# A change to a kernel

A Trainium2 kernel in raw Bass. Each change is traced through the code before it is run; then its result is given, and at the end why.

## The inputs

From the reference program:

~~~python
D_MODEL = 1024
BATCH = 1
SEQ = 512
DEPTH = 2
N_MIXERS = 2
N_NSA_LAYERS = (DEPTH + N_MIXERS - 1) // N_MIXERS
N_SSD_LAYERS = DEPTH // N_MIXERS
NSA_HEADS = 16
NSA_HEAD_DIM = 64
NSA_KV_GROUPS = 4
NSA_HEADS_PER_GROUP = NSA_HEADS // NSA_KV_GROUPS
COMP_BLOCK = 32
COMP_STRIDE = 16
COMP_HIDDEN = 256
SEL_BLOCK = 64
N_SELECT = 16
N_LOCAL_BLOCKS = 2
WINDOW = 512
N_BRANCHES = 3
WIN_Q_BLOCK = 128
SEL_Q_BLOCK = 16
NSA_Q_DIM = NSA_HEADS * NSA_HEAD_DIM
NSA_KV_DIM = NSA_KV_GROUPS * NSA_HEAD_DIM
NSA_PROJ_DIM = NSA_Q_DIM + 2 * N_BRANCHES * NSA_KV_DIM + NSA_HEADS * N_BRANCHES
SSD_EXPAND = 2
SSD_D_INNER = SSD_EXPAND * D_MODEL
SSD_HEAD_DIM = 64
SSD_HEADS = SSD_D_INNER // SSD_HEAD_DIM
SSD_GROUPS = 4
SSD_STATE = 128
SSD_CONV = 4
SSD_CHUNK = 128
SSD_CONV_DIM = SSD_D_INNER + 2 * SSD_GROUPS * SSD_STATE
SSD_PROJ_DIM = SSD_D_INNER + SSD_CONV_DIM + SSD_HEADS
FFN_HIDDEN = 2816
FFN_CONV = 3
RMS_EPS = 1e-6
NEG_INF = -1e30
SEL_FORCE = 1e9
DEPTH_2 = 1
CHUNK = 64
def setup_inputs(seed=0):
    out = dict(first_inputs(seed))
    for name, value in second_inputs(seed + 1).items():
        if name != "x":
            out[name + "_2"] = value
    return out
def setup_inputs(seed=0):
    import zlib
    import numpy as np
    out = dict(_drawn_inputs(seed))
    spreads = {}
    factors = {'ssd_conv_b': 3.601, 'ssd_d': 3.685, 'ada_b_2': 3.679, 'norm_gains_2': 8.0}
    for name, (base, spread) in spreads.items():
        noise = np.random.default_rng([zlib.crc32(name.encode()), seed]).standard_normal(out[name].shape)
        drawn = base * np.exp(spread * noise) if base else spread * noise
        out[name] = __import__('jax').numpy.asarray(drawn.astype(out[name].dtype))
    for name, factor in factors.items():
        out[name] = (out[name] * factor).astype(out[name].dtype)
    return out
~~~

## The kernel

This version passes the check below. Parts that the changes do not touch are left out, as marked.

~~~python
from contextlib import ExitStack
import numpy as np
import concourse.bass as bass
from concourse import mybir
F32 = mybir.dt.float32
F32R = mybir.dt.float32r
ALU = mybir.AluOpType
ACT = mybir.ActivationFunctionType
AX = mybir.AxisListType
P = 128
S = 512
NT = S // P
# ... lines 13 to 17 left out
HD = 64
NQ = 8
NC = (S - 32) // 16 + 1
SH = 32
# ... lines 22 to 26 left out
QSCALE = HD ** -0.5
# ... lines 28 to 132 left out
def cols_of(half):
    return slice(half * S // 2, (half + 1) * S // 2)
# ... lines 135 to 170 left out
def few(half):
    return slice(0, NT) if half is None else slice(2 * half, 2 * half + 2)
# ... lines 173 to 216 left out
class Chain:
    def __init__(self, eng, sem):
        self.eng, self.sem, self.n, self.off = eng, sem, 0, 0
    def __call__(self, ins):
        ins.then_inc(self.sem, 1)
        self.n += 1
        return self.n + self.off
    def wait(self, value=None):
        self.eng.wait_ge(self.sem, self.n + self.off if value is None else value)
def build(nc, w8, w22, xT, params, heads, w_cmp, w_ada, out):
    with ExitStack() as ctx:
        def sem(name):
            return ctx.enter_context(nc.semaphore(name))
        base = [16512]
        def sb(name, shape, dt=F32, at=None):
            size = 4 * int(np.prod(shape[1:]))
            size = (size + 31) // 32 * 32
            if at is None:
                at = base[0]
                base[0] += size
            assert at + size <= 229344, (name, at + size)
            t = nc.alloc_sbuf_tensor_at(name, shape, dt, offset=at)
            where[name] = at
            return t
# ... lines 241 to 258 left out
        def at(kb):
            return arena + int(kb * 1024)
# ... lines 261 to 282 left out
        w1_k = sb("w1_k", [P, 16, 256], F32, at(83))
        w1_v = sb("w1_v", [P, 16, 256], F32, at(99))
        pbuf = sb("pbuf", [P, 3, 4, S], F32, at(83))
        pt = sb("pt", [P, 2, 4, S], F32, at(107))
        mbig = sb("mbig", [P, S], F32, at(123))
        mcmp = sb("mcmp", [P, NT, NC], F32, at(125))
        gtok = sb("gtok", [P, NT, 48], F32, at(125.5))
        stat = sb("stat", [P, 4, 32], F32, at(126.25))
        kct = sb("kct", [P, 2, NC], F32, at(126.75))
        cstat = sb("cstat", [P, 2, 32], F32, at(127))
        cbias = sb("cbias", [P, 4], F32, at(127.25))
        rowok = sb("rowok", [P, 1], F32, at(127.3125))
        vz = sb("vz", [P, NT, 4, HD], F32, where["sqr"])
        ptc = sb("ptc", [P, 2, 2, P], F32, where["ssum"])
        gt = sb("gt", [P, S], F32, where["tmp"])
        w_gate = sb("w_gate", [P, KD, 64], F32, at(120.25))
        sel2 = sb("sel2", [P, 48], F32, at(122.5))
        hg = sb("hg", [P, 2, 4, 32], F32, where["tmp"] + 2048)
        hv = sb("hv", [P, 2, 4, NT, 32], F32, at(44))
        ada_acc = sb("ada_acc", [P, 2, ADA_SLICE], F32, at(16))
        ada_w = sb("ada_w", [P, ADA_RING, ADA_SLICE], F32, at(22))
        cv = sb("cv", [P, CH, S], F32, at(32))
        zb = sb("zb", [P, NZ, S], F32, at(80))
        yhi = sb("yhi", [P, NZ, S], F32R, at(48))
        ylo = sb("ylo", [P, NZ, S], F32R, at(16))
        xdt = sb("xdt", [P, SH, HD], F32, at(0))
        xdec = sb("xdec", [P, SH, HD], F32, at(8))
        state = sb("state", [P, SH, HD], F32, at(16))
# ... lines 311 to 317 stand in the diff
                sb("xbuf2", [P, S], F32, at(124.25)), sb("xbuf3", [P, S], F32, at(127.25))]
        cum_t = sb("cum_t", [SH, NT, P], F32, at(127.25))
        exp_t = sb("exp_t", [SH, NT, P], F32, at(124.25))
        spad = sb("spad", [P, UP], F32, at(116))
        cacc = sb("cacc", [P, 2, S], F32, at(118.25))
        w_dt = sb("w_dt", [P, KD, SH], F32, at(112))
        dsum = sb("dsum", [P, S], F32, at(114))
        sel4 = sb("sel4", [P, SH], F32, at(125))
        hpar = sb("hpar", [P, 4, SH], F32, at(125.25))
        dtk = sb("dtk", [P, NT, 2, SH], F32, at(126.25))
        acs = sb("acs", [P, 3, NT, SH], F32, at(122.25))
        gst = sb("gst", [P, 3, 4 * NT], F32, at(124))
        dw = sb("dw", [P, 5, NT, SH], F32, at(102))
        cc = sb("cc", [P, KD, S], F32, at(32))
        cy = sb("cy", [P, KD, S], F32, at(48))
        yc_hi = sb("yc_hi", [P, KD, S], F32R, at(64))
        yc_lo = sb("yc_lo", [P, KD, S], F32R, at(80))
        m_conv = sb("m_conv", [P, KD, S], F32, at(96))
        cpad = sb("cpad", [P, UP], F32, at(112))
        cyt = sb("cyt", [P, 2, S], F32, at(115))
        mt = sb("mt", [P, KD, S], F32, at(32))
        t_hi = sb("t_hi", [P, 4, 4, S // 2], F32R, at(48))
        t_f = sb("t_f", [P, 4, 4, S // 2], F32, at(64))
        t_lo = sb("t_lo", [P, 4, 4, S // 2], F32R, at(80))
        m_last = sb("m_last", [P, KD, S], F32, at(80))
        hid_at = [at(96 + 2 * k) for k in range(8)] + [at(64 + 2 * k) for k in range(8)] \
            + [at(32 + 2 * k) for k in range(6)]
        hid_f = [sb(f"hid_f{k}", [P, S], F32, hid_at[k]) for k in range(KF)]
# ... lines 346 to 355 left out
        bank = [ctx.enter_context(nc.psum_tensor(f"bank{k}", [P, 512], F32)) for k in range(8)]
# ... lines 357 to 420 left out
        s_pv = sem("pv_made")
        s_oh = sem("output_quarters_hi")
        s_ol = sem("output_quarters_taken")
        s_ada_w = [sem(f"ada_w_landed{k}") for k in range(ADA_RING)]
        s_ada_k = sem("ada_blocks_summed")
        s_adap = sem("ada_slices_spread")
        s_csil = sem("c_silu")
        s_mod = sem("modulation_kept")
        s_cacc = sem("conv_sums_made")
        s_cv = sem("conv_silu_made")
        s_dt = sem("dt_steps")
        s_dta = sem("dt_act_steps")
        s_dtp = sem("dt_summed_by_token")
        s_dtk = sem("dt_kept")
        s_xtp = sem("x_turned")
        s_xd = sem("x_dt_made")
        s_bt = sem("b_kept")
        s_ac = sem("cumsums_made")
        s_acv = sem("cumsums_kept")
        s_dec = sem("decays_made")
        s_xdec = sem("x_decayed")
        s_cb = sem("cb_made")
        s_cbk = sem("cb_kept")
        s_rows = sem("cumsum_rows_kept")
        s_erows = sem("cumsum_row_exps")
        s_stored = sem("cumsum_rows_stored")
        s_row = [sem(f"cumsum_row_spread{k}") for k in range(4)]
        s_xrow = [sem(f"exp_row_spread{k}") for k in range(4)]
# ... lines 449 to 455 stand in the diff
        s_gq = sem("group_squares_made")
        s_gs = sem("group_sums_made")
        s_gn = sem("group_norm_steps")
        s_gr = sem("group_roots_made")
        s_gb = sem("group_rstd_spread")
        s_yk = sem("y_kept")
        s_st = sem("state_products")
        s_stk = sem("state_kept")
        s_out = sem("out_stored")
        s_tsum = sem("operand_sums_made")
        s_thi = sem("operand_sums_hi")
        s_tlo = sem("operand_sums_lo")
        s_wsum = sem("weight_sums_made")
        s_uhi = sem("pair_units_hi_made")
        s_ulo = sem("pair_units_lo_made")
        s_prod = sem("pair_products_made")
        s_seed = sem("first_products_copied")
        s_u2 = sem("second_sums_kept")
        s_u3 = sem("third_sums_kept")
        s_c22 = sem("corner_tails_added")
        s_c12 = sem("gate_tails_added")
        s_hh = sem("hidden_heads_made")
        def col(name, k=0, rows=P):
            c = COL[name] + k
            return par[0:rows, c:c + 1]
        block = ctx.enter_context(nc.Block())
        def segs(U):
            if U // 2 == 1:
                return xbuf[U][:, :]
# ... lines 485 to 490 stand in the diff
            return bank[4 + n % 2]
        def quarter(x, s):
            t, qt = step_of(s)
            return x[:, t, qt * P:(qt + 1) * P]
        def out_slice(qt):
            return bank[6][:, qt * P:(qt + 1) * P]
        def out_done(eng, s):
            if s % 4 == 3:
                eng.wait_ge(s_xt, XT["NSA_OUT"] + s // 4 + 1)
            else:
                eng.wait_ge(s_ol, 3 * (s // 4) + s % 4 + 1)
        def turn_bank_free(eng, n):
            if n >= 2 and USERS[n - 2] == "turn":
                eng.wait_ge(s_tk, turns_to(n - 1))
            elif n >= 2:
                eng.wait_ge(s_csm, USERS[:n - 1].count("score"))
        def gates_of(t):
            at_ = 24 * (t // 4) + 3 * (t % 4)
            return slice(at_, at_ + 13, 12)
        def psum_ap(t):
            return bank[t][:, :]
        def in_bank(c):
            return bank[IN_RING[c % 6]]
        def out_bank(name, t):
            return OUT_BANKS.get(name, (2, 3, 0, 1, 0, 1, 2, 3))[t]
        def in_ring_left(before, name):
            last = {IN_RING[c % 6]: c for c in range(TILES[before])}
            return [[(s_ev, EV[before] + last[out_bank(name, t)] + 1)] for t in range(8)]
# ... lines 519 to 525 left out
        def hid_hi_last(k, tok):
# ... lines 527 to 534 left out
            if tok == slice(0, S):
# ... lines 536 to 550 left out
        def _(sp):
# ... lines 552 to 577 left out
            def row_of(rows, U):
                return rows[U // 8, 4 * (U % 8):4 * (U % 8) + 4, :].rearrange("h t -> (h t)")\
                    .unsqueeze(0).to_broadcast([P, S])
# ... lines 581 to 607 left out
            for g in range(RAWS, TOTAL):
                load(g)
                if g == START["SSD_IN"] + 8:
                    sp.wait_ge(s_pe, START["SSD_IN"])
                    sp.dma_start(hpar[:, 0:2, :].rearrange("p a h -> p (a h)"), heads.to_broadcast([P, 2 * SH]))\
# ... lines 613 to 639 left out
        def _(pool):
# ... lines 641 to 648 left out
            chain(pool.memset(usum[:, :], 1.0))
            chain.wait()
            chain(pool.affine_select(out=usum[:, :], in_=usum[:, :], compare_op=ALU.is_ge, fill=0.0,
# ... lines 652 to 662 left out
            def add_update(name, half, js=range(KD)):
                for j in js:
                    pool.wait_ge(s_add, RES[name] + KD * half + j + 1)
                    hs = cols_of(half)
                    pool.tensor_tensor(h[:, j, hs], tmp[:, j % 2, hs], h[:, j, hs], ALU.add).then_inc(s_h, 1)
            pool.wait_ge(s_sq, 1)
            pool.memset(vz[:, :, :, :], 0.0).then_inc(s_vz, 1)
            for name in ("NSA_OUT", "DOWN1"):
                add_update(name, HEAD)
                add_update(name, TAIL)
            def weight_sums(name):
                for n in range(PAIRS[name]):
                    gate = PAIR0[name] + 2 * n
                    a1, a2 = raw[RAW_OF[gate]], raw[RAW_OF[gate + 1]]
                    s2, s1, s3, s4 = (wsum[:, k, :] for k in range(4))
                    for g in (gate, gate + 1):
                        pool.wait_ge(s_raw[RAW_OF[g]], 16 * (RAW_NTH[g] + 1))
                    if n:
                        pool.wait_ge(s_ulo, unit_made(name, n - 1, "S21"))
                    pool.tensor_tensor(s1, a2[:, 0:S], a2[:, S:2 * S], ALU.add).then_inc(s_wsum, 1)
                    pool.wait_ge(s_wsum, sums_done(name, n, 1))
                    pool.tensor_tensor(s2, s1, a1[:, 0:S], ALU.subtract).then_inc(s_wsum, 1)
                    if n:
                        pool.wait_ge(s_ulo, unit_made(name, n - 1, "S34"))
                    pool.tensor_tensor(s3, a1[:, 0:S], a2[:, 0:S], ALU.subtract).then_inc(s_wsum, 1)
                    pool.wait_ge(s_wsum, sums_done(name, n, 2))
                    pool.tensor_tensor(s4, a1[:, S:2 * S], s2, ALU.subtract).then_inc(s_wsum, 1)
            def decay_state(G):
                c, hs = G // 4, slice(8 * (G % 4), 8 * (G % 4) + 8)
                pool.wait_ge(s_y, 2 * G + 2)
                pool.wait_ge(s_stk, G - 4 + 1)
                pool.tensor_tensor(state[:, hs, :], state[:, hs, :],
# ... lines 695 to 706 stand in the diff
                c, g = G // 4, G % 4
                for U in (2 * G, 2 * G + 1) if c else ():
                    pool.wait_ge(s_xrow[U % 4], 16 * ((U - 8) // 4 + 1))
                    b = xbuf[U % 4][:, :].rearrange("p (a l) -> p a l", a=4)
                    pool.tensor_tensor(b, b, cv[:, 4 + g, c * P:(c + 1) * P].unsqueeze(1).to_broadcast([P, 4, P]),
                                       ALU.mult).then_inc(s_cx, 1)
                if G < 4 * (NT - 1):
                    decay_x(G)
                if 4 <= G - 1 < 4 * (NT - 1):
                    decay_state(G - 1)
            for name in ("SSD_OUT", "DOWN2", "CONV_OUT"):
                add_update(name, HEAD)
                add_update(name, TAIL)
            weight_sums("UP3")
            add_update("DOWN3", HEAD)
            add_update("DOWN3", TAIL, range(0, KD, 2))
        @block.tensor
        def _(pe):
            def token_sums(to, src, half, first, last):
                for t in tiles_of(half):
                    mm = pe.matmul(to[:, t:t + 1], src[:, t * P:(t + 1) * P], ones[:, 0:1],
                                   start=first and t == tiles_of(half)[0], stop=last, skip_group_check=True)
                return mm
            def sums_before(q):
                pe.wait_ge(s_sq, SUMMED[q, None])
                if q:
                    pe.wait_ge(s_sqrt, NORM[q, None] - 1)
                token_sums(stat_ps, ssum, None, True, True).then_inc(s_stat, 1)
# ... lines 735 to 746 left out
            def spread(q, half):
                pe.wait_ge(s_rt, NORM[q, half])
                for t in tiles_of(half):
                    mm = pe.matmul(bc_bank(q)[:, t * P:(t + 1) * P], rt[:, t:t + 1].to_broadcast([P, P]), ident[:, :],
# ... lines 751 to 764 left out
            def product(bk, g, kb, k, last, hi, lo, tok=slice(0, S), split=False):
                w = g % SLOTS
                cols = slice(kb * P, (kb + 1) * P)
# ... lines 768 to 772 left out
            def pair_product(name, n, what, role):
# ... lines 774 to 778 left out
                for kb in range(4):
                    cols = slice((k0 + at_ + kb) * P, (k0 + at_ + kb + 1) * P)
# ... lines 781 to 817 left out
            def dt_tile(bk):
                for kb in range(KD):
                    cg = slice(SH * (kb % 4), SH * (kb % 4) + SH)
# ... lines 821 to 864 left out
            def project_out(name, hi, lo, q, freed, skip=0, only=None, ada=None, between=(), in_tail=()):
# ... lines 866 to 875 left out
                def block_of(t, p, kb, tok=slice(0, S)):
# ... lines 877 to 968 left out
            for c in range(V_FIRST, V_FIRST + 4):
                pe.wait_ge(s_lo, c + 1)
                w = c % SLOTS
                for kk in range(2):
                    k = 2 * (c - V_FIRST) + kk
                    cols = slice(kk * S, (kk + 1) * S)
                    for t in range(NT):
                        tk = slice(t * P, (t + 1) * P)
# ... lines 977 to 997 left out
            for kb in range(KD):
                cg = slice(64 * (kb % 2), 64 * (kb % 2) + 64)
# ... lines 1000 to 1006 left out
            for g in range(4):
                for hh in range(2):
                    mm = pe.matmul(bank[4][(g % 2) * HD:(g % 2 + 1) * HD, (g // 2) * NC:(g // 2 + 1) * NC],
# ... lines 1010 to 1014 left out
            for g in range(4):
                for hh in range(2):
                    mm = pe.matmul(bank[5][:, g * HD:(g + 1) * HD],
# ... lines 1018 to 1029 left out
            def scores(s):
# ... lines 1031 to 1034 left out
                for r in range(2):
                    for a in range(2):
                        rows, g = slice(a * HD, (a + 1) * HD), 2 * r + a
# ... lines 1038 to 1041 left out
            def compressed_scores(t):
# ... lines 1043 to 1045 left out
                for qt in range(NT):
                    for a in range(2):
                        rows = slice(a * HD, (a + 1) * HD)
# ... lines 1049 to 1069 left out
            def pv(s):
# ... lines 1071 to 1074 left out
                for r in range(2):
                    for kb in range(qt + 1):
                        for a in range(2):
                            g = 2 * j + a
                            pe.matmul(out_slice(qt)[a * HD:(a + 1) * HD, :],
                                      vtok[:, kb, r * 256 + g * HD:r * 256 + (g + 1) * HD],
                                      pt[:, s % 2, 2 * r + a, kb * P:(kb + 1) * P], start=r == 0 and kb == 0,
                                      stop=False, skip_group_check=True)
                for a in range(2):
                    mm = pe.matmul(out_slice(qt)[a * HD:(a + 1) * HD, :], vz[:, qt, 2 * j + a, :],
# ... lines 1085 to 1130 left out
            def cumulate_rows():
                pe.wait_ge(s_dtk, 1)
                for c in range(NT):
                    mm = pe.matmul(bank[5][0:SH, c * P:(c + 1) * P], dtk[:, c, 1, :], usum[:, :],
                                   start=True, stop=True)
                mm.then_inc(s_ac, 1)
            def cumulate():
                pe.wait_ge(s_rows, 1)
                for c in range(NT):
                    pe.transpose(bank[5][:, c * SH:(c + 1) * SH], cum_t[:, c, :], ident[0:SH, 0:SH])
                    mm = pe.matmul(bank[5][:, (NT + c) * SH:(NT + c + 1) * SH], ones[:, :], dtk[:, c, 1, :],
                                   start=True, stop=True)
                mm.then_inc(s_ac, 1)
            modulated_kept = [[(s_mod, ADA_HALF)] if b == 6 else left
                              for b, left in zip(IN_RING, out_banks_left("DOWN1"))]
            def turn_b(c):
                if c:
                    pe.wait_ge(s_bt, c)
                for g in range(4):
                    mm = pe.transpose(bank[1][:, g * P:(g + 1) * P], cv[:, g, c * P:(c + 1) * P], ident[:, :])
                mm.then_inc(s_xtp, 1)
            def turn_x(G):
                c, g = G // 4, G % 4
                if G >= 2:
                    pe.wait_ge(s_xd, G - 1)
                for k in range(4):
                    mm = pe.transpose(turned_x(G)[:, k * P:(k + 1) * P],
                                      cv[:, 8 + 4 * g + k, c * P:(c + 1) * P], ident[:, :])
                mm.then_inc(s_xtp, 1)
            def products_cb(G):
                c, g = G // 4, G % 4
                tok = slice(c * P, (c + 1) * P)
                if G:
                    pe.wait_ge(s_cbk, G)
                pe.matmul(bank[6][:, 0:P], cv[:, g, tok], cv[:, 4 + g, tok], start=True, stop=True)\
                    .then_inc(s_cb, 1)
            def outputs(G):
                c, g = G // 4, G % 4
                pe.wait_ge(s_xd, G + 1)
                if G >= 2:
                    pe.wait_ge(s_yk, G - 1)
                for v in range(2):
                    U = 2 * G + v
                    pe.wait_ge(s_w, U + 1)
                    if c:
                        pe.wait_ge(s_cx, U - 8 + 1)
                        pe.wait_ge(s_stk, 4 * (c - 1) + g + 1)
                    for k in range(4):
                        hd = 8 * g + 4 * v + k
                        o = y_bank(G)[(hd % 2) * HD:(hd % 2 + 1) * HD, (hd // 2 % 4) * P:(hd // 2 % 4 + 1) * P]
                        mm = pe.matmul(o, xdt[:, hd, :], segs(U)[:, k * P:(k + 1) * P],
                                       start=True, stop=c == 0, skip_group_check=True)
                        if c:
                            mm = pe.matmul(o, state[:, hd, :], xbuf[U % 4][:, k * P:(k + 1) * P],
                                           start=False, stop=True, skip_group_check=True)
                    mm.then_inc(s_y, 1)
# ... lines 1187 to 1194 stand in the diff
                pe.matmul(bank[7][:, :], btoks[c % 2][:, g, :],
                          xdec[:, 8 * g:8 * g + 8, :].rearrange("p h d -> p (h d)"),
                          start=True, stop=True).then_inc(s_st, 1)
            def group_sums(G):
                c, g = G // 4, G % 4
                pe.wait_ge(s_gq, G + 1)
                for r in range(4):
                    mm = pe.matmul(stat_ps[:, 4 * g + c:4 * g + c + 1], tmp[:, 1, r * P:(r + 1) * P], ones[:, 0:1],
                                   start=r == 0, stop=r == 3)
                mm.then_inc(s_gs, 1)
            def spread_group(g):
                for t in range(NT):
                    mm = pe.matmul(bank[g % 2][:, t * P:(t + 1) * P],
                                   gst[:, 2, 4 * g + t:4 * g + t + 1].to_broadcast([P, P]), ident[:, :],
                                   start=True, stop=True)
                mm.then_inc(s_gb, 1)
            def spread_ready(g):
                pe.wait_ge(s_gn, g + 1)
                if g >= 2:
                    pe.wait_ge(s_hid, KF + 4 * (g - 1))
                spread_group(g)
            def scan_ahead():
                pe.wait_ge(s_cv, 24)
                pe.wait_ge(s_ev, EV["SSD_IN"] + 39)
                turn_b(0)
                turn_x(0)
                products_cb(0)
                turn_x(1)
# ... lines 1223 to 1242 left out
            pe.wait_ge(s_xd, 4 * NT)
# ... lines 1244 to 1277 left out
        def _(act):
            chain = Chain(act, s_act)
            def weight_hi(g):
# ... lines 1281 to 1283 left out
                if g in (GATE_PANEL, DT_PANEL):
                    act.activation(small[:, 14:15], par[:, 0:1], ACT.Copy).then_inc(s_hi, 1)
# ... lines 1286 to 1293 left out
                act.activation(whi[g % SLOTS][:, 0:n], raw[RAW_OF[g]][:, 0:n], ACT.Copy).then_inc(s_hi, 1)
            def stats_root(q, half=None):
                act.wait_ge(s_stat, NORM[q, half])
                act.activation(root[:, few(half)], stat_bank(q, half)[:, few(half)], ACT.Sqrt, scale=1.0 / D,
                               bias=eps).then_inc(s_sqrt, 1)
            def stats_keep(q):
                act.wait_ge(s_bc, NORM[q, None])
                act.activation(rstd_b[:, :], bc_ps[:, :], ACT.Copy).then_inc(s_rb, 1)
# ... lines 1302 to 1305 left out
            def project_out(name, m, q):
# ... lines 1307 to 1309 left out
                for g in range(START[name], held_panel(name, TILES[name] - HELD)):
                    t, p = PLACE[g]
                    if p == last_part(name):
                        act.wait_ge(s_pe, made(g))
                        act.activation(m[:, t, :], bank[out_bank(name, t)][:, :], ACT.Copy).then_inc(s_m, 1)
# ... lines 1315 to 1322 left out
            def take(name, m, t, half):
                return act.activation(m[:, t, cols_of(half)], bank[out_bank(name, t)][:, cols_of(half)], ACT.Copy)
# ... lines 1325 to 1335 left out
            def plain_seam(before, m, q, gain, added):
                def operand(half, js):
                    for j in js:
                        act.wait_ge(s_h, RES[before] + KD * half + j + 1)
                        act.activation(xhi[:, j, cols_of(half)], h[:, j, cols_of(half)], ACT.Copy, scale=gain(j))\
# ... lines 1341 to 1357 left out
            def ffn_up(name, layer, hidden_before, q):
                st, ev = START[name], EV[name]
                def first_tap(c):
                    k = layer * 44 + c
                    act.wait_ge(s_ev, ev + c + 1)
                    act.activation(tmp[:, c % 2, :], upad[:, c % 2, 2:2 + S], ACT.Identity,
                                   scale=col("ffn_w", 3 * k + 2), bias=col("ffn_b", k)).then_inc(s_tap, 1)
                def post(c):
# ... lines 1366 to 1369 left out
                    else:
                        act.wait_ge(s_hid, hidden_before + t + 1)
                        act.activation(hid_hi[:, t, :], hid[:, :], ACT.Copy).then_inc(s_xh, 1)
# ... lines 1373 to 1388 left out
            chain(act.activation(small[:, 29:30], small[:, 30:31], ACT.Copy))
# ... lines 1390 to 1393 left out
            act.activation(whi[0][:, 0:half], raw[0][:, 0:half], ACT.Copy).then_inc(s_first_hi, 1)
            act.wait_ge(s_gain, 16)
            for j in range(KD):
                act.wait_ge(s_x[j], 16)
                act.activation(xhi[:, j, :], h[:, j, :], ACT.Copy, scale=col("gains", j)).then_inc(s_xh, 1)
                if j == 1:
                    act.wait_ge(s_raw[0], 16)
                    act.activation(whi[0][:, half:D], raw[0][:, half:D], ACT.Copy).then_inc(s_hi, 1)
# ... lines 1402 to 1409 left out
            act.activation(csil[:, 0:1], csil[:, 0:1], ACT.Copy).then_inc(s_csil, 1)
# ... lines 1411 to 1418 left out
            for kv, dup in enumerate((dk, dv)):
                act.wait_ge(s_pos, 2 * kv + 2)
                act.wait_ge(s_ev, taken(2 * kv + 1))
                for half in range(2):
                    for a in range(2):
                        act.dma_start(dup[half * HD:(half + 1) * HD, a:a + 3:2, :],
                                      stg[a * HD:(a + 1) * HD, 2 * kv:2 * kv + 2, half, :]).then_inc(s_dup[kv], 16)
            for c in range(V_FIRST, GATES):
                weight_hi(c + SLOTS)
            def gelu(kv):
                act.wait_ge(s_cbias, kv + 1)
                for hh in range(2):
                    src = bank[kv][:, hh * 132:(hh + 1) * 132].rearrange("p (g c) -> p g c", c=33)[:, :, 0:32]
                    if kv:
                        dst, src = hv[:, hh, :, :, :], src.unsqueeze(2).to_broadcast([P, 4, NT, 32])
# ... lines 1434 to 1447 left out
            def exps(s, heads_):
                n, b = (step_of(s)[1] + 1) * P, s % 4
                act.wait_ge(s_nb, 1 + s)
                for g in heads_:
                    act.activation(pbuf[:, s % 3, g, 0:n], pbuf[:, s % 3, g, 0:n], ACT.Exp, scale=QSCALE,
                                   bias=stat[:, b, 4 + g:5 + g], accum_out=stat[:, b, 8 + g:9 + g])\
                        .then_inc(s_e, 1)
            def compressed_exps(t):
                act.wait_ge(s_cd, t + 1)
                p = pcmp[:, t % 2, :, :, 0:NC].rearrange("p a q c -> p (a q) c")
                act.activation(p, p, ACT.Exp, scale=QSCALE).then_inc(s_ce, 1)
            def keep_turned(s):
# ... lines 1460 to 1462 left out
                for u, gs in enumerate(turned_units(s)):
                    at_ = TURN_AT[s] + u
                    act.wait_ge(s_T, turns_to(at_ + 1))
                    act.activation(pt[:, s % 2, gs[0]:gs[-1] + 1, 0:n],
                                   turn_bank(at_)[:, 0:len(gs) * n].rearrange("p (g n) -> p g n", n=n), ACT.Copy)\
                        .then_inc(s_tk, 1)
                if s % 4 == 0:
# ... lines 1470 to 1473 left out
                    act.activation(ptc[:, t % 2, :, :].rearrange("p a q -> p (a q)"), turn_bank(at_)[:, 0:2 * P],
                                   ACT.Copy).then_inc(s_tk, 1)
            def out_hi(s):
                act.wait_ge(s_pv, s + 1)
                act.activation(quarter(o_hi, s), out_slice(step_of(s)[1]), ACT.Copy)\
# ... lines 1479 to 1500 left out
            def ssd_tap(c):
# ... lines 1502 to 1504 left out
                act.activation(cacc[:, c % 2, :], spad[:, 3:3 + S], ACT.Identity,
                               scale=col("ssd_w", 4 * c + 3), bias=col("ssd_b", c)).then_inc(s_tap, 1)
# ... lines 1507 to 1514 left out
            def softplus(part):
                if part == 0:
# ... lines 1517 to 1519 left out
                    act.activation(dw[:, 1, :, :], dw[:, 1, :, :], ACT.Exp, scale=-1.0).then_inc(s_dta, 1)
# ... lines 1521 to 1524 left out
            def segment_exps(G):
# ... lines 1526 to 1530 left out
                for U in (2 * G, 2 * G + 1):
# ... lines 1532 to 1536 left out
                    for k in range(4):
                        hd = 4 * (U % 8) + k
                        ins = act.activation(segs(U)[:, k * P:(k + 1) * P], rowb[U % 4][:, k * P:(k + 1) * P],
                                             ACT.Relu, scale=-1.0, bias=acs[:, 0, c, hd:hd + 1])
                    ins.then_inc(s_rl, 1)
                for U in (2 * G, 2 * G + 1):
                    act.wait_ge(s_rl, U + 1)
                    act.activation(segs(U), segs(U), ACT.Exp, scale=-1.0).then_inc(s_ee, 1)
            def keep_b(c):
                act.wait_ge(s_xtp, 5 * c + 1)
                if c >= 2:
                    act.wait_ge(s_st, 4 * (c - 1))
                act.activation(btoks[c % 2][:, :, :].rearrange("p g n -> p (g n)"), bank[1][:, :], ACT.Copy)\
                    .then_inc(s_bt, 1)
            def first_exps():
                act.wait_ge(s_acv, 1)
                act.activation(exp_t[:, :, :], cum_t[:, :, :], ACT.Exp).then_inc(s_erows, 1)
                segment_exps(0)
                weight_hi(st + 39 + SLOTS)
                act.activation(acs[:, 1:3, :, :], acs[:, 1:3, :, :], ACT.Exp).then_inc(s_dec, 1)
                segment_exps(1)
                keep_b(0)
                segment_exps(2)
            weight_hi(st + SLOTS + 1)
            stats_root(Q_SSD_PRE)
            weight_hi(st + SLOTS + 2)
            stats_keep(Q_SSD_PRE)
            ssd_tap(0)
            for c in range(1, 41):
                if c == 2:
                    weight_hi(st + c + 1 + SLOTS)
                if 3 < c < 39:
                    weight_hi(st + c + SLOTS)
                if c < DT_AT:
                    ssd_tap(c)
                    ssd_silu(c - 1)
                elif c == DT_AT:
                    ssd_silu(c - 1)
                else:
                    ssd_silu(c)
# ... lines 1577 to 1590 stand in the diff
                if G:
                    act.wait_ge(s_gs, G)
                act.activation(tmp[:, 1, :].rearrange("p (r l) -> p r l", r=4),
                               zb[:, 4 * g:4 * g + 4, c * P:(c + 1) * P], ACT.Square).then_inc(s_gq, 1)
            def group_roots(g):
                act.wait_ge(s_gs, 4 * (NT - 1) + g + 1)
                act.activation(gst[:, 1, 4 * g:4 * g + 4], stat_ps[:, 4 * g:4 * g + 4], ACT.Sqrt,
                               scale=1.0 / (4 * P), bias=eps).then_inc(s_gr, 1)
            for G in range(4 * NT):
# ... lines 1600 to 1607 stand in the diff
                if g == 2 and c + 1 < NT - 1:
                    keep_b(c + 1)
                if G == 4 * NT - 1:
                    group_roots(1)
                if G >= 1:
                    group_square(G - 1)
            for j in range(NZ):
                if j == 2:
                    group_roots(2)
                if j == 4:
                    group_square(4 * NT - 1)
                if j == 6:
                    group_roots(3)
                if j == 8:
                    weight_hi(st + 40 + SLOTS)
                act.wait_ge(s_hid, KF + j + 1)
                act.activation(yhi[:, j, :], zb[:, j, :], ACT.Copy).then_inc(s_xh, 1)
            project_out("SSD_OUT", m_x, Q_SSD_POST)
            plain_seam("SSD_OUT", m_x, Q_SSD_POST, lambda j: col("gains", 48 + j), 3 * (KD - 1))
            ffn_up("UP2", 1, KF + NZ, Q_F2_PRE)
            project_out("DOWN2", m_x, Q_F2_POST)
            def shifted_seam(before, name, m, post, q, shift, scaled_x):
                def squares(half, js):
                    for j in js:
                        act.wait_ge(s_h, RES[before] + KD * half + j + 1)
                        if j >= 2:
                            act.wait_ge(s_pq, PQ_AT[q, half] + j - 1)
                        act.activation(sqr[:, j % 2, cols_of(half)], h[:, j, cols_of(half)], ACT.Square)\
# ... lines 1636 to 1662 left out
            for c in range(24):
                weight_hi(st + c + SLOTS)
                if c >= 16:
                    act.wait_ge(s_hid, MADE["CONV_IN"] + 2 * KD + c - 16 + 1)
                    act.activation(yc_hi[:, c - 16, :], cyt[:, c % 2, :], ACT.Copy).then_inc(s_xh, 1)
# ... lines 1668 to 1670 left out
            def unit_hi(name, n, unit):
# ... lines 1672 to 1674 left out
                w, cols = slot_of(name, place), slice(k0 * P, (k0 + nb) * P)
# ... lines 1676 to 1686 left out
                act.activation(whi[w][:, cols], src, ACT.Copy).then_inc(s_uhi, 1)
            def sums_hi(t):
                act.wait_ge(s_tsum, (1, 5, 9, 13)[t])
                act.activation(t_hi[:, t, :, :], t_f[:, t, :, :], ACT.Copy).then_inc(s_thi, 1)
            def hidden_hi(k):
                act.wait_ge(s_hid, base_t + k + 1)
                hid_hi_free(act, k)
                act.activation(hid_hi_last(k, slice(0, S)), hid_f[k][:, :].rearrange("p (a n) -> p a n", a=2),
                               ACT.Copy).then_inc(s_xh, 1)
# ... lines 1696 to 1707 left out
            def seed(n):
# ... lines 1709 to 1713 left out
                act.activation(half_of(pair_bank(n, "Y")), half_of(pair_bank(n, "X")), ACT.Copy).then_inc(s_seed, 1)
            def keep_u2(n):
# ... lines 1716 to 1718 left out
                act.activation(u2[:, n % 2, :], half_of(pair_bank(n, "Y")), ACT.Copy).then_inc(s_u2, 1)
            def keep_u3(n):
# ... lines 1721 to 1723 left out
                act.activation(u3[:, :], half_of(pair_bank(n, "Y")), ACT.Copy).then_inc(s_u3, 1)
# ... lines 1725 to 1776 left out
        def _(dve):
            chain = Chain(dve, s_dve)
            def weight_lo(g):
# ... lines 1780 to 1782 left out
                if g in (GATE_PANEL, DT_PANEL):
                    to, gain0 = (w_gate, 0) if g == GATE_PANEL else (w_dt, 32)
                    dve.wait_ge(s_raw[RAW_OF[g]], 16 * (RAW_NTH[g] + 1))
                    dve.tensor_tensor(to[:, :, :], raw[RAW_OF[g]][:, 0:n].rearrange("p (k f) -> p k f", k=KD),
                                      par[:, COL["gains"] + gain0:COL["gains"] + gain0 + KD].unsqueeze(2)
                                      .to_broadcast([P, KD, n // KD]), ALU.mult).then_inc(s_lo, 1)
# ... lines 1789 to 1797 left out
            def operand_lo(name, j, gain, half=HEAD, tok=slice(0, S)):
# ... lines 1799 to 1893 left out
            def add_square(m, t, half, last):
                tok = slice(0, S) if half is None else cols_of(half)
# ... lines 1896 to 1902 left out
                ins = dve.tensor_tensor(ssum[:, tok], ssum[:, tok], tmp[:, 0, tok], ALU.add)
                if last:
                    ins.then_inc(s_sq, 1)
                else:
                    chain(ins)
# ... lines 1908 to 1923 left out
            def ffn_up(name, layer, xt_at, tile_at, q):
# ... lines 1925 to 1934 left out
                def convolve(c):
# ... lines 1936 to 1942 left out
                    ins = dve.scalar_tensor_tensor(out=tmp[:, v, :], in0=upad[:, v, 0:S],
                                                   scalar=col("ffn_w", 3 * k),
                                                   in1=tmp[:, v, :], op0=ALU.mult, op1=ALU.add)
                    if v == 0:
                        ins.then_inc(s_cg, 1)
                        if c:
                            lo_of(c - 2)
                    else:
                        chain(ins)
# ... lines 1952 to 2021 left out
            for t in range(NT):
                ins = dve.tensor_scalar(vtok[:, t, :], bank[4 + t][:, :], rt[:, t:t + 1], None, ALU.mult)
            ins.then_inc(s_v, 1)
# ... lines 2025 to 2037 left out
            for qt in range(NT):
                rows = slice(32 * qt, 32 * qt + NC)
                ins = dve.tensor_copy(vz[rows, qt, :, :].rearrange("p g d -> p (g d)"), bank[5][rows, 0:4 * HD])
            ins.then_inc(s_kv, 1)
# ... lines 2042 to 2071 left out
            def compressed_masked(t):
# ... lines 2073 to 2085 left out
                dve.tensor_tensor(p, p, cstat[:, b, 0:8].unsqueeze(2).to_broadcast([P, 8, NC]), ALU.subtract)\
                    .then_inc(s_cd, 1)
            def compressed_scaled(t):
# ... lines 2089 to 2099 left out
                dve.tensor_tensor(p, p, cstat[:, b, 24:32].unsqueeze(2).to_broadcast([P, 8, NC]), ALU.mult)\
# ... lines 2101 to 2150 left out
            def ssd_convolve(c):
                dve.wait_ge(s_tap, 44 + c + 1)
                for tap in (2, 1, 0):
                    ins = dve.scalar_tensor_tensor(
                        out=cacc[:, c % 2, :], in0=spad[:, tap:tap + S], scalar=col("ssd_w", 4 * c + tap),
                        in1=cacc[:, c % 2, :], op0=ALU.mult, op1=ALU.add)
                    if tap:
                        chain(ins)
                        chain.wait()
                    else:
                        ins.then_inc(s_cacc, 1)
                dve.wait_ge(s_cacc, c + 1)
            def softplus(part):
                if part == 0:
                    dve.wait_ge(s_dtp, 1)
                    dve.tensor_tensor(dw[:, 0, :, :], bank[5][:, 0:NT * SH].rearrange("p (t h) -> p t h", t=NT),
                                      hpar[:, 0, :].unsqueeze(1).to_broadcast([P, NT, SH]), ALU.add).then_inc(s_dt, 1)
                elif part == 1:
                    dve.wait_ge(s_dta, 3)
                    dve.tensor_scalar(dw[:, 2, :, :], dw[:, 1, :, :], 1.0, None, ALU.add).then_inc(s_dt, 1)
                    dve.wait_ge(s_dt, 2)
                    chain(dve.tensor_scalar(dw[:, 4, :, :], dw[:, 2, :, :], 1.0, 1e-30, ALU.subtract, ALU.max))
                elif part == 2:
                    chain.wait()
                    chain(dve.reciprocal(dw[:, 4, :, :], dw[:, 4, :, :]))
                    chain.wait()
                    dve.tensor_tensor(dw[:, 4, :, :], dw[:, 4, :, :], dw[:, 1, :, :], ALU.mult).then_inc(s_dt, 1)
                else:
                    dve.wait_ge(s_dt, 3)
                    dve.wait_ge(s_dta, 4)
                    chain(dve.tensor_tensor(dw[:, 3, :, :], dw[:, 3, :, :], dw[:, 4, :, :], ALU.mult))
                    chain(dve.tensor_scalar(dw[:, 2, :, :], dw[:, 2, :, :], 1.0, None, ALU.is_equal))
                    chain.wait()
                    dve.tensor_tensor(dw[:, 2, :, :], dw[:, 2, :, :], dw[:, 1, :, :], ALU.mult).then_inc(s_dt, 1)
                    dve.wait_ge(s_dt, 4)
                    dve.tensor_tensor(dw[:, 3, :, :], dw[:, 3, :, :], dw[:, 2, :, :], ALU.add).then_inc(s_dt, 1)
                    dve.wait_ge(s_dt, 5)
                    dve.scalar_tensor_tensor(out=dtk[:, :, 0, :], in0=dw[:, 0, :, :], scalar=0.0, in1=dw[:, 3, :, :],
                                             op0=ALU.max, op1=ALU.add).then_inc(s_dt, 1)
                    dve.tensor_scalar(hpar[:, 3, :], hpar[:, 2, :], -1.0, None, ALU.mult).then_inc(s_dt, 1)
                    dve.wait_ge(s_dt, 7)
                    dve.tensor_tensor(dtk[:, :, 1, :], dtk[:, :, 0, :],
                                      hpar[:, 3, :].unsqueeze(1).to_broadcast([P, NT, SH]), ALU.mult).then_inc(s_dtk, 1)
            def x_dt(G):
                c, k = G // 4, G % 4
                dve.wait_ge(s_xtp, G + 1 + min(c + 1, NT - 1))
# ... lines 2197 to 2217 stand in the diff
                tok = slice(c * P, (c + 1) * P)
                dve.wait_ge(s_y, 2 * G + 2)
                for r in range(4):
                    x_ = cv[:, 8 + 4 * g + r, tok]
                    chain(dve.scalar_tensor_tensor(
                        out=x_, in0=x_, scalar=col("dskip", 4 * g + r), in1=y_bank(G)[:, r * P:(r + 1) * P],
                        op0=ALU.mult, op1=ALU.add))
                chain.wait()
                dve.tensor_tensor(zb[:, 4 * g:4 * g + 4, tok], zb[:, 4 * g:4 * g + 4, tok],
                                  cv[:, 8 + 4 * g:12 + 4 * g, tok], ALU.mult).then_inc(s_yk, 1)
            def keep_state(G):
                c, g = G // 4, G % 4
                dve.wait_ge(s_st, G + 1)
                hs = slice(8 * g, 8 * g + 8)
                pr = bank[7][:, :].rearrange("p (h d) -> p h d", h=8)
                if c == 0:
                    dve.tensor_copy(state[:, hs, :], pr).then_inc(s_stk, 1)
                else:
                    dve.wait_ge(s_sm, G - 4 + 1)
                    dve.tensor_tensor(state[:, hs, :], state[:, hs, :], pr, ALU.add).then_inc(s_stk, 1)
            weight_lo(st + SLOTS + 1)
            stats(Q_SSD_PRE)
            weight_lo(st + SLOTS + 2)
            dve.wait_ge(s_rb, KEPT[Q_SSD_PRE])
            for c in range(41):
                if c == DT_AT + 12:
                    dve.wait_ge(s_ac, 1)
                    dve.tensor_copy(cum_t[:, :, :].rearrange("h c t -> h (c t)"), bank[5][0:SH, :])\
                        .then_inc(s_rows, 1)
                if c == DT_AT + 14:
                    dve.wait_ge(s_ac, 2)
                    sums = bank[5][:, 0:2 * NT * SH].rearrange("p (a c h) -> p a c h", a=2, c=NT)
                    chain(dve.tensor_copy(acs[:, 0, :, :], sums[:, 0, :, :]))
                    chain(dve.tensor_copy(acs[:, 2, :, :], sums[:, 1, :, :]))
                    chain.wait()
                    dve.tensor_tensor(acs[:, 1, :, :], acs[:, 2, :, :], acs[:, 0, :, :], ALU.subtract)\
# ... lines 2254 to 2278 left out
            def inverse_roots(g):
                cols = slice(4 * g, 4 * g + 4)
# ... lines 2281 to 2439 left out
            def unit_lo(name, n, unit):
# ... lines 2441 to 2443 left out
                w, cols = slot_of(name, place), slice(k0 * P, (k0 + nb) * P)
# ... lines 2445 to 2451 left out
            def hidden_lo(k):
                dve.wait_ge(s_xh, XT["DOWN3"] + 1 + k)
                dve.tensor_tensor(hid_l[k][:, :].rearrange("p (a n) -> p a n", a=2),
                                  hid_f[k][:, :].rearrange("p (a n) -> p a n", a=2),
                                  hid_hi_last(k, slice(0, S)).bitcast(F32), ALU.subtract).then_inc(s_xt, 1)
# ... lines 2457 to 2552 left out
def pack(inputs):
# ... lines 2554 to 2570 left out
    q = w[:, :D].reshape(D, 2, 2, 4, HD).transpose(0, 1, 3, 2, 4).reshape(D, D)
# ... lines 2572 to 2574 left out
    nsa_out = v["nsa_w_out"][0].reshape(2, 2, 4, HD, D).transpose(0, 2, 1, 3, 4).reshape(D, D)
# ... lines 2576 to 2598 left out
    par = np.concatenate(
# ... lines 2600 to 2603 left out
        + [cols(np.repeat(v["ssd_d"][0], HD)), cols(v["ssd_norm_w"][0]), cols(v["c_2"][0]), cols(v["ada_b_2"][0]),
           v["nsa_cmp_w2"][0].reshape(2, 2, P, HD).transpose(2, 0, 1, 3).reshape(P, 256),
           taps(v["conv_w_2"][0], KD),
           np.concatenate([v["nsa_cmp_pos"][0].reshape(2, 2, 8, 2, HD).transpose(4, 0, 3, 2, 1).reshape(HD, 64)] * 2)], 1)
# ... lines 2608 to 2625 left out
~~~

## The check

Each version is built for the chip and then run in the instruction-level simulator with its race detector on. The run must end, and the outputs must be finite and agree with the reference within bounds. A version can fail by a data race, a semaphore race, a deadlock, NaN or inf, wrong values, a read of memory that it has not written, or a refusal by the build. The simulator fills memory that was never written with NaN and refuses most reads of bytes that still belong to an earlier tile.

## Change 1, to the kernel above

~~~diff
--- before.py
+++ after.py
@@ -311,7 +311,6 @@
         btoks = [sb("btok0", [P, 4, P], F32, where["tmp"]), sb("btok1", [P, 4, P], F32, at(24))]
         ebuf = sb("ebuf", [P, 2, S], F32, at(26))
         usum = sb("usum", [P, P], F32, at(129.25))
-        cbuf = [sb("cbuf0", [P, P], F32, at(129.75)), sb("cbuf1", [P, P], F32, at(31))]
         rowb = [sb("row0", [P, S], F32, at(112)), sb("row1", [P, S], F32, at(114)),
                 sb("row2", [P, S], F32, at(116)), sb("row3", [P, S], F32, where["ssum"])]
         xbuf = [sb("xbuf0", [P, S], F32, at(118.25)), sb("xbuf1", [P, S], F32, at(120.25)),
@@ -449,7 +448,6 @@
         s_sm = sem("states_decayed")
         s_rl = sem("segments_clamped")
         s_ee = sem("segment_exps")
-        s_xda = sem("first_heads_decayed")
         s_w = sem("ssd_weights_made")
         s_cx = sem("c_scaled")
         s_y = sem("y_made")
@@ -485,6 +483,8 @@
             return (ebuf if U // 2 % 2 == 0 and U >= 2 else sqr)[:, U % 2, :]
         def y_bank(G):
             return bank[3 - G % 2]
+        def masked_cb(G):
+            return bank[6][:, (1 + G % 2) * P:(2 + G % 2) * P]
         def turned_x(G):
             return bank[(4, 0)[G % 2]]
         def turn_bank(n):
@@ -695,12 +695,12 @@
                                    acs[:, 2, c, hs].unsqueeze(2).to_broadcast([P, 8, HD]),
                                    ALU.mult).then_inc(s_sm, 1)
             def decay_x(G):
-                c, hs = G // 4, slice(8 * (G % 4) + (4 if G >= 4 else 0), 8 * (G % 4) + 8)
+                c, hs = G // 4, slice(8 * (G % 4), 8 * (G % 4) + 8)
                 pool.wait_ge(s_xd, G + 1)
                 if c:
                     pool.wait_ge(s_st, G - 4 + 1)
                 pool.tensor_tensor(xdec[:, hs, :], xdt[:, hs, :],
-                                   acs[:, 1, c, hs].unsqueeze(2).to_broadcast([P, 4 if c else 8, HD]),
+                                   acs[:, 1, c, hs].unsqueeze(2).to_broadcast([P, 8, HD]),
                                    ALU.mult).then_inc(s_xdec, 1)
             pool.wait_ge(s_dec, 1)
             for G in range(4 * NT):
@@ -1187,8 +1187,6 @@
             def states(G):
                 c, g = G // 4, G % 4
                 pe.wait_ge(s_xdec, G + 1)
-                if c:
-                    pe.wait_ge(s_xda, G - 4 + 1)
                 pe.wait_ge(s_bt, c + 1)
                 if G:
                     pe.wait_ge(s_stk, G)
@@ -1577,14 +1575,6 @@
                     softplus(c - DT_AT - 3)
                     if c == 38:
                         first_exps()
-            def decay_x(G):
-                c, g = G // 4, G % 4
-                act.wait_ge(s_dec, 1)
-                act.wait_ge(s_xd, G + 1)
-                act.wait_ge(s_st, G - 4 + 1)
-                for hd in range(8 * g, 8 * g + 4):
-                    ins = act.activation(xdec[:, hd, :], xdt[:, hd, :], ACT.Copy, scale=acs[:, 1, c, hd:hd + 1])
-                ins.then_inc(s_xda, 1)
             def group_square(G):
                 c, g = G // 4, G % 4
                 act.wait_ge(s_yk, G + 1)
@@ -1600,8 +1590,6 @@
                 c, g = G // 4, G % 4
                 if 3 <= G + 1 < 4 * NT:
                     segment_exps(G + 1)
-                if 4 <= G + 1 < 4 * (NT - 1):
-                    decay_x(G + 1)
                 if G == 4 * NT - 2:
                     act.activation(small[:, 13:14], small[:, 12:13], ACT.Sqrt)
                     group_roots(0)
@@ -2197,21 +2185,19 @@
                 if c:
                     dve.wait_ge(s_y, 2 * (G - 4) + 2)
                     dve.wait_ge(s_xdec, G - 4 + 1)
-                    if c > 1:
-                        dve.wait_ge(s_xda, G - 8 + 1)
                 dve.tensor_tensor(xdt[:, 8 * k:8 * k + 8, :], turned_x(G)[:, :].rearrange("p (h d) -> p h d", h=8),
                                   dtk[:, c, 0, 8 * k:8 * k + 8].unsqueeze(2).to_broadcast([P, 8, HD]),
                                   ALU.mult).then_inc(s_xd, 1)
             def causal_cb(G):
                 dve.wait_ge(s_cb, G + 1)
-                dve.tensor_tensor(cbuf[G % 2][:, :], bank[6][:, 0:P], usum[:, :], ALU.mult).then_inc(s_cbk, 1)
+                dve.tensor_tensor(masked_cb(G), bank[6][:, 0:P], usum[:, :], ALU.mult).then_inc(s_cbk, 1)
             def weights(G):
                 dve.wait_ge(s_cbk, G + 1)
                 for v in range(2):
                     U = 2 * G + v
                     dve.wait_ge(s_ee, U + 1)
                     b = segs(U).rearrange("p (a l) -> p a l", a=4)
-                    dve.tensor_tensor(b, b, cbuf[G % 2][:, :].unsqueeze(1).to_broadcast([P, 4, P]), ALU.mult)\
+                    dve.tensor_tensor(b, b, masked_cb(G).unsqueeze(1).to_broadcast([P, 4, P]), ALU.mult)\
                         .then_inc(s_w, 1)
             def gated(G):
                 c, g = G // 4, G % 4
~~~

### Trace

1. The diff, hunk by hunk.
- Hunk 1 removes the SBUF tiles `cbuf0`, `cbuf1`.
- Hunk 2 removes the semaphore `s_xda`.
- Hunk 3 adds `masked_cb(G)`, a [128, 128] fp32 slice of PSUM `bank[6]`.
- Hunk 4 widens GpSimd's `decay_x` to 8 heads of `xdec` for every G.
- Hunk 5 removes PE's wait on `s_xda` in `states`.
- Hunks 6 and 7 remove ScalarE's `decay_x` and its call, with its waits on `s_dec`, `s_xd`, `s_st`.
- Hunk 8 removes VectorE's wait on `s_xda` in `x_dt`; `causal_cb` now writes `masked_cb(G)`, and `weights` reads it.

2. Hunks 1 and 2. The tiles had fixed `at=` addresses, so no other tile moves. Every printed use of `cbuf` and `s_xda` is in the diff and is removed. No dangling name shows in the printed lines.

3. Columns of `bank[6]`. `masked_cb(G)` is `bank[6][:, (1 + G % 2) * P:(2 + G % 2) * P]`. G=0 gives 128:256, G=1 gives 256:384, G=8 gives 128:256, G=15 gives 256:384. All lie inside 512 columns. PE's `products_cb` writes `bank[6][:, 0:P]`. The addresses are disjoint, but all three regions are in one bank and span all 128 partitions, so all four quadrants.

4. Are the new operands legal? `causal_cb` is `dve.tensor_tensor(masked_cb(G), bank[6][:, 0:P], usum[:, :], ALU.mult)`: one PSUM input, one SBUF input, an fp32 PSUM output. `weights` is `dve.tensor_tensor(b, b, masked_cb(G)...)`, where `b` comes from `segs(U)`, which is `xbuf`, `ebuf` or `sqr`. `xbuf` and `ebuf` are SBUF by their `sb` lines. `sqr` is an SBUF address through `where["sqr"]`. The Trainium skill, "PSUM — Partial Sum Buffer", lets VectorE write 4-byte types to PSUM and take one tensor input from it. Both instructions fit those rules.

5. Who writes `masked_cb(G)` before its first read? `causal_cb(G)` writes it and increments `s_cbk` to G+1. `weights(G)` begins with `dve.wait_ge(s_cbk, G + 1)`. For G=0 it waits for 1, for G=15 for 16. The read follows a completed write of the same columns. `start=True` of the next `products_cb` clears written-bits of the bank and leaves the data. No matmul accumulates on these columns, so the values stay intact. The earlier user of columns 128:384 is `out_slice` in the attention stage. Its calls are left out; it wrote the same tensor name.

6. Is PE's write into `bank[6]` kept apart from the new VectorE reads of that bank? The PE side is:
`if G: pe.wait_ge(s_cbk, G)` and then `pe.matmul(bank[6][:, 0:P], ...)`.
So `products_cb(G + 1)` is released when `s_cbk` reaches G+1, which is the completion of `causal_cb(G)`. That is the same value that releases `weights(G)`.
- G=0: `s_cbk` = 1 frees the matmul of `products_cb(1)` into 0:128, and the two reads of 128:256 for U=0 and U=1.
- G=7: `s_cbk` = 8 frees `products_cb(8)` and the reads of 256:384 for U=14 and U=15.
- G=14: `s_cbk` = 15 frees `products_cb(15)` and the reads of 128:256 for U=28 and U=29.
- G=15 has no later product.
Before the change `weights` read SBUF only. The sole VectorE access to `bank[6]` was `causal_cb`, and `s_cbk` covered it. After the change the bank has two more readers per G, and these increment `s_w`. `products_cb` has no wait on `s_w`. `weights` waits on `s_cbk` and `s_ee` and has no wait on `s_cb`.

7. Can call order supply the edge? The PE and VectorE call loops are left out, so both arrangements are tested against the printed functions.
- PE may issue `outputs(G)`, with `pe.wait_ge(s_w, U + 1)` up to 2G+2, before `products_cb(G + 1)`. Then the wait on `s_cbk` in `products_cb` would be redundant, because `s_w` = 2G+2 already implies `causal_cb(G)`. Two `cbuf` slots would also have no use.
- VectorE may run one ahead: `causal_cb(G + 1)`, with `dve.wait_ge(s_cb, G + 2)`, before `weights(G)`. The two slots point to this order. Then `weights(G)` is after `products_cb(G + 1)`. But `causal_cb(G + 1)` raises `s_cbk` to G+2, which frees `products_cb(G + 2)` while `weights(G)` still reads the bank. With G=0, `s_cbk` = 2 frees `products_cb(2)` against the reads for U=0 and U=1. That pair is closed if `outputs(0)` stands before `products_cb(2)` on PE.
The printed lines hold no wait that ties a `products_cb` to the `weights` reads. The page cited in step 4 states that a TensorE write and a VectorE read in the same bank and quadrant collide even at disjoint columns, and that the guard must be by bank. On the printed lines the pair is unordered: a PSUM bank conflict on `bank[6]`, from the first chunk on.

8. Hunk 4, GpSimd's wider `decay_x`. G=0 gives heads 0:8, as before. G=4 gives 0:8 where it had 4:8. G=11, the last call under `G < 4 * (NT - 1)`, gives 24:32. The broadcast `[P, 8, HD]` matches. `xdt` is covered by `pool.wait_ge(s_xd, G + 1)` and `acs[:, 1]` by `pool.wait_ge(s_dec, 1)`. The overwrite of `xdec` is covered by `pool.wait_ge(s_st, G - 4 + 1)`, which is 1 at G=4 and 8 at G=11. These are the three waits that ScalarE's copy carried. All operands are SBUF.

9. Hunks 5 and 8, the removed `s_xda` waits. `states(G)` keeps `pe.wait_ge(s_xdec, G + 1)`, which now covers all 8 heads: 5 at G=4, 12 at G=11. `x_dt(G)` keeps `dve.wait_ge(s_xdec, G - 4 + 1)`. At G=8 it waits for 5, the end of `decay_x(4)`, the only remaining non-PE reader of those `xdt` heads. At G=15 it waits for 12, and GpSimd makes exactly 12 increments. Both orders hold and no wait goes unmet.

10. Hunks 6 and 7: did later ScalarE work lean on the removed waits? `keep_b(c)` has its own `s_xtp` and `s_st` waits. `group_square` has `s_yk` and `s_gs`. `group_roots` has `s_gs`. `segment_exps` rewrites `segs(U)`, and its first waits are left out. The removed `act.wait_ge(s_dec, 1)` ordered ScalarE's own exp of `acs[:, 1:3]` against its read of `acs[:, 1]`, and that read is gone. `segment_exps` reads `acs[:, 0]`. No lost order appears in the printed lines.

11. Weighing. The move of the decay to GpSimd keeps its waits. The new operands are legal, the masked values are written before they are read, and no count leads to a hang. The fault that remains is the one of steps 6 and 7: `weights` now reads `bank[6]` while the next `products_cb` may write another part of the same bank, gated only by `s_cbk`. The call loops are not printed, and a PE order with `outputs(G)` ahead of each such product would close it. On the printed lines the forecast is a data race reported as a PSUM bank conflict, early in the scan.

Verdict before the run: it fails with a data race (chance of passing: 22 in 100).

### Result

The version failed with a data race.

~~~text
PsumBankConflict: PSUM bank conflict (core 0): PE WRITE(bank6) and the earlier DVE READ(bank6) both use PSUM bank 6, partitions 0-31, and nothing orders them: the earlier instruction is DVE instruction #1271 and engine PE is only synchronized with DVE instructions through #1269.
Prior Instruction I-20408 : DVE TensorTensor wait:S[segment_exps]>=2 out=[dt.float32@sqr_63_set+512:[[1024, 128], [1, 512]]] in=[dt.float32@sqr_63_set+512:[[1024, 128], [1, 512]], dt.float32@bank6_set+128:[[512, 128], [0, 4], [1, 128]]] op=AluOpType.mult  update:S[ssd_weights_made]++1
Current Instruction I-7570 :  PE Matmult wait:S[cb_kept]>=1 out=[dt.float32@bank6_set:[[512, 128], [1, 128]]] in=[dt.float32@cv_112_set+2560:[[12288, 128], [1, 128]], dt.float32@cv_112_set+512:[[12288, 128], [1, 128]]] start_tensor_calc=True stop_tensor_calc=True tile_size=(128, 128) tile_position=(0, 0)  update:S[cb_made]++1
~~~

## Trying a fix

Step 6 found this fault. The matmul waiting for `cb_kept` at 1 is `products_cb(1)`; DVE #1271, waiting for `segment_exps` at 2, is U=1 of `weights(0)`. PE is synchronized only through #1269. `products_cb(G)` must also wait until `s_w` reaches 2G.

~~~diff
--- before.py
+++ after.py
@@ -1163,4 +1163,5 @@
                 if G:
                     pe.wait_ge(s_cbk, G)
+                    pe.wait_ge(s_w, 2 * G)
                 pe.matmul(bank[6][:, 0:P], cv[:, g, tok], cv[:, 4 + g, tok], start=True, stop=True)\
                     .then_inc(s_cb, 1)
~~~

At G=1 the wait for 2 covers both reads of `weights(0)`; at G=15 the wait for 30 covers U=29. The failed run had DVE issue those first reads before `products_cb(1)`, so `causal_cb(1)` stands behind them and that product cannot deadlock. The risk is a later left-out call order in which `weights(G - 1)` sits behind PE work queued after `products_cb(G)`. A regular look-ahead of one makes that unlikely. Chance of passing: 82 in 100.

The patched version passed the check.

The run confirms that PE's wait for `s_w` at 2G closes the pair and that every later G passes without deadlock; the patched version was not run on a chip. It cures the fault and keeps the change, though no run tested a hunk alone. It gives up the overlap of `products_cb(G)` with `weights(G - 1)`. The look-ahead of one named before that run is a guess at left-out loops.

## Why change 1 failed

The deciding rule comes from the Trainium skill, "PSUM — Partial Sum Buffer": a TensorE write and a VectorE read in one bank and quadrant collide even at disjoint columns. In the original kernel `weights` read `cbuf` in SBUF, so `s_cbk` covered the one printed VectorE reader of the bank in the scan. A chip would be exposed too: by that page an overlap raises `PSUM_COLLISION` and the reader mostly gets wrong data (not run on a chip).

The trace in hindsight. The forecast was right. Step 6 decided it: its G=0 line names the reported pair. Three side statements are wrong, and none touches the forecast. Step 5 says the calls of `out_slice` are left out, but those in `pv` and `out_hi` are printed, and it is not the only earlier user of those columns: the line that writes `vtok` reads `bank[4 + t][:, :]`, which is `bank[6]` at t=2. That same VectorE read makes step 6's "sole VectorE access" true only of the printed scan functions. Step 7 says the two slots point to VectorE running one ahead, and the first run refutes that order for G=0.

Step 7 rested on left-out call loops. The first run settles both of its doubts for G=0: `outputs(0)` does not precede `products_cb(1)`, since its wait on `s_w` would have ordered the pair; and `causal_cb(1)` does not precede `weights(0)`, since its `s_cb` wait would have done the same. Steps 4, 5 and 10 leaned partly on left-out lines; the patched version keeps those operands and removed waits, and it passed.

To carry over. When a change moves a buffer from SBUF into spare columns of a PSUM bank that matmuls still write, list every new VectorE or ScalarE access to that bank. Check that semaphore waits, direct or through a chain, order each such access against every access by another engine to the same bank and quadrant, in whichever direction the program needs. A wait that covers only the copy-out of the matmul's result does not cover later reads of the bank.
